# A change to a kernel

A Trainium2 kernel in raw Bass. Each change is traced through the code before it is run; then its result is given, and at the end why.

## The inputs

From the reference program:

~~~python
D_MODEL = 1024
BATCH = 1
SEQ = 256
DEPTH = 1
POOL_WIDTH = 512
POOL_WINDOWS = (2, 4, 8, 16)
POOL_GROUPS = len(POOL_WINDOWS)
POOL_GROUP_WIDTH = POOL_WIDTH // POOL_GROUPS
N_HEADS = 8
HEAD_DIM = 64
ATTN_WIDTH = N_HEADS * HEAD_DIM
N_IDX_HEADS = 4
IDX_DIM = 64
IDX_SCALE = (IDX_DIM ** -0.5) * (N_IDX_HEADS ** -0.5)
ATTN_SCALE = HEAD_DIM ** -0.5
TOPK_MAX = 256
Q_BLOCK = 128
REL_BUCKETS = 32
REL_MAX_DIST = 128
N_BRANCHES = 2
N_EXPERTS = 32
TOP_K_EXPERTS = 4
D_FF = D_MODEL
SWIGLU_LIMIT = 7.0
SWIGLU_ALPHA = 1.702
RMS_EPS = 1e-5
NEG_BIG = -1e30
SPLIT_SIZES = (POOL_WIDTH, ATTN_WIDTH, ATTN_WIDTH, ATTN_WIDTH,
               N_IDX_HEADS * IDX_DIM, IDX_DIM, N_IDX_HEADS, N_BRANCHES * D_MODEL)
D_IN = sum(SPLIT_SIZES)
kernel_name = "hybrid_pool_dsa_gated_moe_block"
_drawn_inputs = setup_inputs
def setup_inputs(seed: int = 0) -> dict:
    key = jax.random.key(seed)
    ks = jax.random.split(key, 20)
    f32 = jnp.float32
    nrm = lambda k, shape, sc: jax.random.normal(k, shape, f32) * sc
    return {
        "x": nrm(ks[0], (BATCH, SEQ, D_MODEL), 1.0),
        "mix_norm": 1.0 + nrm(ks[1], (DEPTH, D_MODEL), 0.02),
        "w_in": nrm(ks[2], (DEPTH, D_MODEL, D_IN), D_MODEL ** -0.5),
        "pool_w": nrm(ks[3], (DEPTH, POOL_GROUPS, POOL_GROUP_WIDTH, POOL_GROUP_WIDTH), POOL_GROUP_WIDTH ** -0.5),
        "pool_scale": 1.0 + nrm(ks[4], (DEPTH, POOL_WIDTH), 0.1),
        "w_branch_pool": nrm(ks[5], (DEPTH, POOL_WIDTH, D_MODEL), POOL_WIDTH ** -0.5),
        "w_branch_attn": nrm(ks[6], (DEPTH, ATTN_WIDTH, D_MODEL), ATTN_WIDTH ** -0.5),
        "rel_bias": nrm(ks[7], (REL_BUCKETS, N_HEADS), 0.5),
        "w_out": nrm(ks[8], (DEPTH, D_MODEL, D_MODEL), D_MODEL ** -0.5),
        "ffn_norm": 1.0 + nrm(ks[9], (DEPTH, D_MODEL), 0.02),
        "w_router": nrm(ks[10], (DEPTH, D_MODEL, N_EXPERTS), D_MODEL ** -0.5),
        "b_router": nrm(ks[11], (DEPTH, N_EXPERTS), 0.01),
        "w1": nrm(ks[12], (DEPTH, N_EXPERTS, D_MODEL, 2 * D_FF), D_MODEL ** -0.5),
        "b1": nrm(ks[13], (DEPTH, N_EXPERTS, 2 * D_FF), 0.01),
        "w2": nrm(ks[14], (DEPTH, N_EXPERTS, D_FF, D_MODEL), D_FF ** -0.5),
        "b2": nrm(ks[15], (DEPTH, N_EXPERTS, D_MODEL), 0.01),
        "final_norm": 1.0 + nrm(ks[16], (D_MODEL,), 0.02),
    }
def setup_inputs(seed=0):
    import zlib
    import numpy as np
    out = dict(_drawn_inputs(seed))
    spreads = {}
    factors = {'b1': 8.0, 'b2': 8.0, 'final_norm': 2.854}
    for name, (base, spread) in spreads.items():
        noise = np.random.default_rng([zlib.crc32(name.encode()), seed]).standard_normal(out[name].shape)
        drawn = base * np.exp(spread * noise) if base else spread * noise
        out[name] = __import__('jax').numpy.asarray(drawn.astype(out[name].dtype))
    for name, factor in factors.items():
        out[name] = (out[name] * factor).astype(out[name].dtype)
    return out
~~~

## The kernel

This version passes the check below. Parts that the changes do not touch are left out, as marked.

~~~python
import concourse.bass as bass
from concourse import mybir
from contextlib import ExitStack
import math
import numpy as np
P = 128
SEQ, D = 256, 1024
TB = SEQ // P
KD = D // P
HALF = 512
POOL_WINDOWS = (2, 4, 8, 16)
NH, DH = 8, 64
NIH, DI = 4, 64
TOPK = SEQ // 4
BUCKETS, MAX_DIST = 32, 128
NE, TOPE = 32, 4
F = D
LIMIT, ALPHA, EPS = 7.0, 1.702, 1e-5
NEG_BIG = -1e30
MASKED, TAKEN = -3.0e38, -3.3e38
SLOTS = 64
ROUNDS = SEQ // SLOTS
# ... lines 23 to 26 left out
SLOT = 2048
# ... lines 28 to 30 left out
ORDER = (0, 2, 1, 3)
N_PIECES = 52
P_IDX, P_Q, P_K, P_V, P_POOL, P_GATE, P_BP, P_BA, P_WO = 0, 4, 8, 12, 16, 20, 36, 40, 44
STEPS = 12
CHUNK = 2 * SLOT
CHUNKS = 6
# ... lines 37 to 49 stand in the diff
    X = mybir.AxisListType.X
    ctx = ExitStack()
    with ctx:
        def sem(name):
            return ctx.enter_context(nc.semaphore(name))
        base = -(-nc.sbuf_base // 64) * 64
# ... lines 56 to 58 left out
        def at(name, off, n, dt=f32, parts=P):
            assert off + n <= floats, (name, off + n, floats)
            return nc.alloc_sbuf_tensor_at(name, [parts, n], dt, offset=base + 4 * off)[:, :]
# ... lines 62 to 65 left out
        hs = new("hs", TB * D).rearrange("p (b d) -> p b d", b=TB)
        cst = new("cst", K_BAND)
        ident, tri = cst[:, K_ID:K_ID + P], cst[:, K_TRI:K_TRI + P]
# ... lines 69 to 72 left out
        ysh = nc.alloc_sbuf_tensor_at("ysh", [P, D], f32r, offset=base + 4 * o_gffn)[:, :].rearrange("p (c n) -> p c n", c=2)
# ... lines 74 to 82 left out
        sq, var, std, rstd = stat[:, 0:4], stat[:, 4:6], stat[:, 6:8], stat[:, 8:10]
        lsum, linv, nlmax, warm = stat[:, 10:12], stat[:, 12:14], stat[:, 14:16], stat[:, 16:18]
        hmax, nhmax, hsum, hinv = (stat[:, 20 + 4 * i:24 + 4 * i].rearrange("p (r b) -> p r b", r=2) for i in range(4))
        m8 = stat[:, 40:48]
        o_xs = top[0]
        xs = new("xs", TB * D).rearrange("p (b d) -> p b d", b=TB)
# ... lines 89 to 104 left out
        bg = at("bg", o1 + 2048, HALF, f32r)
        b2s = r1[0:2 * NE, 2560:3072]
        xgT = [r1[:, o:o + 1024].rearrange("p (k s) -> p k s", k=KD) for o in (3072, 4352)]
        gTh = at("gTh", o1 + 4096, SEQ, f32r)
        gTl = at("gTl", o1 + 7296, SEQ, f32r)
        gclip = r1[:, 5376:5888]
        act = r1[:, 5888:6400]
        actT = gclip
        assert o_xs - o_wr >= HALF
        ysl = [at("ysl0", o1 + 6400, HALF, f32r), at("ysl1", o_wr, HALF, f32r)]
        parts = r1[:, 6400:6656]
        combT = r1[0:2 * NE, 6912:7168]
        sel = at("sel", o1 + 7552, P, f32r)
        iota_r = r1[:, 7232:7296]
        o_masks = top[0]
        gfin = new("gfin", D)
# ... lines 121 to 135 left out
        eexp = rt[:, 256:320].rearrange("p (b e) -> p b e", b=2)
        comb = rt[:, 320:386].rearrange("p (b e) -> p b e", b=2)
        posn = rt[:, 386:454].rearrange("p (b e) -> p b e", b=2)
        cmax = rt[0:1, 454:455]
        uclip = rt[:, 464:976]
        b1s = rt[:, 464:1488].rearrange("p (i n) -> p i n", i=2)
# ... lines 142 to 147 stand in the diff
        ring = new("ring", FRING * SLOT).rearrange("p (r n) -> p r n", r=FRING)
        o_gates = top[0]
        gates = new("gates", TB * 2 * D).rearrange("p (i b c) -> p i b c", i=2, b=TB)
        skew = at("skew", o_gates, SEQ)[0:NH, :]
        o_split = top[0]
# ... lines 153 to 158 left out
        bu = new("bu", HALF, f32r)
        bank = [ctx.enter_context(nc.psum_tensor(f"bank{i}", [P, HALF], f32)) for i in range(8)]
        GA, UA, GATHER, YT = bank[0:4]
        YSUM = bank[4:8]
# ... lines 163 to 165 left out
        chunk_loaded = [sem(f"chunk_loaded{i}") for i in range(PLACES)]
        chunks_used = sem("chunks_used")
        high_ready, low_ready, piece_used = sem("high_ready"), sem("low_ready"), sem("piece_used")
        x_loaded = [sem(f"x_loaded{b}") for b in range(TB)]
# ... lines 170 to 176 left out
        squares_ready, var_ready, std_ready = sem("squares_ready"), sem("var_ready"), sem("std_ready")
        rstd_ready, h_ready = sem("rstd_ready"), sem("h_ready")
# ... lines 179 to 195 left out
        counts_done = sem("counts_done")
        combT_done, combT_ready = sem("combT_done"), sem("combT_ready")
        count_ready = sem("count_ready")
        sel_ready = sem("sel_ready")
        pick_ready, gather_done, xgT_ready = sem("pick_ready"), sem("gather_done"), sem("xgT_ready")
        gpick_ready, gT_done, gT_ready = sem("gpick_ready"), sem("gT_done"), sem("gT_ready")
        gclip_ready, sig_ready, act_ready = sem("gclip_ready"), sem("sig_ready"), sem("act_ready")
        uclip_ready, gu_ready = sem("uclip_ready"), sem("gu_ready")
        actT_done, actT_ready = sem("actT_done"), sem("actT_ready")
# ... lines 205 to 210 stand in the diff
        first = [
            (o_masks, END - ERING),
            (o_bias + 3 * CHUNK, END),
            (o_bias, END),
            (o_gates, END),
            (o_bias + CHUNK, END),
            (o_bias + 2 * CHUNK, END),
# ... lines 218 to 223 left out
        place = [at(f"place{i}", off, CHUNK) for i, (off, _) in enumerate(first)]
# ... lines 225 to 232 left out
        slots = plan[END - ERING:]
# ... lines 234 to 243 left out
        def _(sp):
            for b in range(TB):
                sp.dma_start(xs[:, b, :], x[b * P:(b + 1) * P, :]).then_inc(x_loaded[b], 16)
# ... lines 247 to 252 left out
            for c0, n in ((C_QI, N_IDX), (C_Q, 512), (C_K, 512), (C_V, 512), (C_POOL, 512),
                          *((C_GATE + 512 * i, 512) for i in range(4))):
                for i in range(2):
                    load(use, w_in_k[:, 4 * i:4 * i + 4, c0:c0 + n], 4, n)
                    use += 1
                    if use == 1:
                        sp.dma_start(hot, bucket_hot).then_inc(table_loaded, 16)
                        sp.dma_start(table, rel_bias).then_inc(table_loaded, 16)
# ... lines 261 to 265 left out
            def chunk(e, j, slot, loaded):
                sp.dma_start(slot, w12[e, j, :, :]).then_inc(loaded, 16)
# ... lines 268 to 279 left out
            for c in range(END):
                if c < PLACES:
                    for signal, n in former_use[c]:
                        sp.wait_ge(signal, n)
                else:
                    sp.wait_ge(chunks_used, 2 * plan[c][2] + 2)
                chunk(c // CHUNKS, c % CHUNKS, place[plan[c][0]], chunk_loaded[plan[c][0]])
            def load_group(r, g):
                for c in range(GROUP * CHUNKS):
# ... lines 289 to 305 stand in the diff
        def _(pool):
            nc.gpsimd.memset(warm, 1.0).then_inc(warm_ready, 1)
            pool.dma_start(band, consts[:, K_BAND:].rearrange("p (m t) -> p m t", t=P)).then_inc(band_loaded, 16)
            pool.dma_start(poolw, pool_w.rearrange("g c d -> c g d")).then_inc(poolw_loaded, 16)
            pool.dma_start(pscale, pool_scale).then_inc(poolw_loaded, 16)
# ... lines 311 to 317 left out
            def causal(ready, t, b, fill, done):
                n = P * (b + 1)
                pool.wait_ge(ready, b + 1)
# ... lines 321 to 325 left out
            pool.dma_start(gffn, ffn_norm.partition_broadcast(P)).then_inc(gffn_loaded, 16)
            pool.dma_start(wr, w_router.rearrange("(k p) e -> p k e", p=P)).then_inc(router_loaded, 16)
            pool.dma_start(br, b_router.partition_broadcast(P)).then_inc(router_loaded, 16)
            pool.dma_start(gcol, ffn_cols).then_inc(router_loaded, 16)
            causal(kept_ready, keepm, 1, NEG_BIG, keepm_ready)
            for n, q in enumerate(ORDER):
                half = slice(HALF * (q % 2), HALF * (q % 2 + 1))
                m = hs[:, q // 2, half]
                pool.wait_ge(gated, 4 + n + 1)
                nc.gpsimd.tensor_tensor(m, m, gates[:, 1, q // 2, half], ALU.add).then_inc(merged, 1)
            pool.wait_ge(piece_used, P_WO)
            pool.dma_start(b1s, b1.rearrange("i p n -> p i n")).then_inc(b1_loaded, 16)
            pool.dma_start(b2s, b2).then_inc(b2_loaded, 16)
            pool.wait_ge(chunks_used, gain_free)
            pool.dma_start(gfin, final_norm.partition_broadcast(P)).then_inc(gfin_loaded, 16)
        @block.scalar
        def _(a):
            a.dma_start(cst, consts[:, 0:K_BAND]).then_inc(cst_loaded, 16)
            a.dma_start(mcol, mix_cols).then_inc(mcol_loaded, 16)
            def squares(i, order):
                for n, q in enumerate(order):
                    b, c = q // 2, q % 2
                    half = slice(c * HALF, (c + 1) * HALF)
                    if i == 0:
                        a.wait_ge(x_loaded[b], 16)
                    elif i == 1:
# ... lines 352 to 360 stand in the diff
                nc.scalar.activation(std[:, b:b + 1], var[:, b:b + 1], ACT.Sqrt, scale=1.0 / D).then_inc(std_ready, 1)
            def fetch_root_table():
                nc.scalar.activation(warm[:, 0:1], warm[:, 1:2], ACT.Sqrt)
            def high(n):
                use = n // 2
# ... lines 366 to 368 left out
                nc.scalar.activation(piece_cols(wh[:, n % LOOK, :], n), ring_piece(n), ACT.Copy).then_inc(high_ready, 1)
            def normed_high():
                a.wait_ge(mcol_loaded, 16)
                for k in range(KD):
                    if k % 2 == 0:
                        a.wait_ge(tp_done, k // 2 + 1)
                    ins = nc.scalar.activation(hTh[:, k, :], bank[k // 2][:, (k % 2) * SEQ:(k % 2 + 1) * SEQ], ACT.Copy,
                                               scale=mcol[:, k:k + 1])
                    if k % 2:
                        ins.then_inc(tp_high, 1)
            def merged_high(banks):
                for j in banks:
                    a.wait_ge(tp_done, 4 + j + 1)
                    nc.scalar.activation(hTh[:, 2 * j:2 * j + 2, :],
                                         bank[j][:, :].rearrange("p (k t) -> p k t", k=2), ACT.Copy).then_inc(tp_high, 1)
            def indexer_operands():
                a.wait_ge(piece_used, P_Q)
                for half in (slice(0, DI), slice(DI, 2 * DI)):
                    nc.scalar.activation(kiT[half, :], bank[5][0:DI, 0:SEQ], ACT.Copy).then_inc(idx_ready, 1)
                nc.scalar.activation(wiT, bank[5][DI:DI + NIH, 0:SEQ], ACT.Copy).then_inc(idx_ready, 1)
                nc.scalar.activation(qiT, bank[4][:, :].rearrange("p (b t) -> p b t", b=2), ACT.Copy)\
                    .then_inc(idx_ready, 1)
            def indexer_relu():
                for b in range(TB):
                    n = P * (b + 1)
                    a.wait_ge(sc_done, b + 1)
                    if b == 0:
                        nc.scalar.activation(wi, bank[5][:, 3 * P:3 * P + TB * NIH].rearrange("p (b i) -> p b i", b=TB),
                                             ACT.Copy).then_inc(idx_ready, 1)
                    else:
                        a.wait_ge(score_ready, 1)
                    for r in range(2):
                        src = bank[4 + 2 * b + r][:, :].rearrange("p (j s) -> p j s", j=2)[:, :, 0:n]
                        nc.scalar.activation(relu[:, r, :, 0:n], src, ACT.Relu,
                                             scale=float(DI ** -0.5 * NIH ** -0.5)).then_inc(relu_ready, 1)
            def group_out(g):
                a.wait_ge(piece_used, P_Q + 4 * (g + 1))
                for b in range(2):
                    src = bank[2 * (g % 2) + b][:, :]
# ... lines 408 to 424 left out
            def mixed_high():
                a.wait_ge(poolw_loaded, 32)
                for g in range(4):
                    a.wait_ge(pool_done, 2 + g // 2 + 1)
                    nc.scalar.activation(mixh[:, g, :], bank[4 + g // 2][:, (g % 2) * SEQ:(g % 2 + 1) * SEQ], ACT.Copy,
                                         scale=pscale[:, g:g + 1]).then_inc(mix_high, 1)
# ... lines 431 to 483 left out
            nc.scalar.activation(bg, b1s[:, 0, :], ACT.Copy).then_inc(b1_high, 1)
            nc.scalar.activation(bu, b1s[:, 1, :], ACT.Copy).then_inc(b1_high, 1)
            fetch_root_table()
            squares(1, ORDER)
            for j in (2, 3):
                a.wait_ge(tp_done, 8 + j + 1)
                nc.scalar.activation(xT[:, 2 * j:2 * j + 2, :],
                                     bank[j][:, :].rearrange("p (k t) -> p k t", k=2), ACT.Copy).then_inc(tp_evac, 1)
# ... lines 492 to 494 left out
            nc.scalar.activation(parts, bank[2][:, 0:SEQ], ACT.Copy).then_inc(parts_ready, 1)
            a.wait_ge(nlmax_ready, 1)
            for b in range(TB):
                nc.scalar.activation(eexp[:, b, :], lg[:, b, 0:NE], ACT.Exp, bias=nlmax[:, b:b + 1])\
                    .then_inc(eexp_ready, 1)
            def copy_xgT(halves, h, buffer):
# ... lines 501 to 538 stand in the diff
                v.wait_ge(squares_ready, 4 * i + squares_needed)
                nc.vector.tensor_scalar(var[:, b:b + 1], sq[:, 2 * b:2 * b + 1], sq[:, 2 * b + 1:2 * b + 2], D * EPS,
                                        ALU.add, ALU.add).then_inc(var_ready, 1)
            def inverse(i, b):
# ... lines 543 to 552 stand in the diff
                                        piece_cols(wh[:, n % LOOK, :], n).bitcast(f32), ALU.subtract)\
                    .then_inc(low_ready, 1)
            def normed_low():
                v.wait_ge(mcol_loaded, 16)
                for k in range(KD):
# ... lines 558 to 564 left out
            def merged_low(banks):
                for j in banks:
                    v.wait_ge(tp_high, 4 + j + 1)
                    k = slice(2 * j, 2 * j + 2)
                    nc.vector.tensor_tensor(hTl[:, k, :], bank[j][:, :].rearrange("p (k t) -> p k t", k=2),
                                            hTh[:, k, :].bitcast(f32), ALU.subtract).then_inc(tp_low, 1)
# ... lines 571 to 695 left out
            def make_sel(e):
                for half in (slice(0, SLOTS), slice(SLOTS, 2 * SLOTS)):
                    ins = nc.vector.tensor_copy(sel[half, half], fold[half, bass.ds(e, 1)].to_broadcast([SLOTS, SLOTS]))
                ins.then_inc(sel_ready, 1)
# ... lines 700 to 727 left out
            v.wait_ge(iota_ready, 1)
            v.wait_ge(router_done, 1)
            routed = [0]
            def link(ins):
                ins.then_inc(routing, 1)
                routed[0] += 1
                v.wait_ge(routing, routed[0])
# ... lines 735 to 741 left out
            nc.vector.tensor_scalar(nlmax, top8[:, :, 0], -1.0, None, ALU.mult).then_inc(nlmax_ready, 1)
# ... lines 743 to 757 left out
            link(nc.vector.scalar_tensor_tensor(out=posn[:, :, 0:NE],
                                                in0=bank[2][:, 0:2 * NE].rearrange("p (b e) -> p b e", b=2),
                                                scalar=1.0, in1=emask, op0=ALU.add, op1=ALU.mult))
            def make_picks(e):
                for b in range(TB):
                    for i in range(2):
# ... lines 764 to 827 stand in the diff
            def transposes(src, columns, ready):
                for c in columns:
                    for b in range(TB):
                        pe.wait_ge(*ready(b, c))
                        for j in (2 * c, 2 * c + 1):
# ... lines 833 to 839 left out
            def three(o, ah, al, bh, bl, start, stop, first_in_bank=True):
                mm(o, ah, bh, start=start and first_in_bank, stop=False, skip_group_check=True)
                mm(o, ah, bl, start=False, stop=False, skip_group_check=True)
                return mm(o, al, bh, start=False, stop=stop, skip_group_check=True)
# ... lines 844 to 1003 left out
            lo, hi = slice(0, SLOTS), slice(SLOTS, 2 * SLOTS)
            def bias1(bk, t):
                mm(bk[:, :], sel, t, start=True, stop=False)
            def residual(q):
                mm(YSUM[q][:, :], ident, xs[:, q // 2, HALF * (q % 2):HALF * (q % 2 + 1)], start=True, stop=False,
                   skip_group_check=True)
# ... lines 1010 to 1019 left out
            pe.wait_ge(sel_ready, 1)
# ... lines 1021 to 1031 left out
            mm(bank[2][:, NE:2 * NE], tri, emask[:, 1, :], start=False, stop=True).then_inc(rank_done, 1)
            for b in range(TB):
                ins = mm(bank[3][:, 0:NE], ones, emask[:, b, :], start=b == 0, stop=b == 1)
            ins.then_inc(counts_done, 1)
            residual(3)
            def gather(h):
                for k in range(4):
                    d = slice((4 * h + k) * P, (4 * h + k + 1) * P)
                    for b in range(TB):
                        ins = mm(GATHER[:, k * P:(k + 1) * P], hs[:, b, d], pick[:, b, :],
                                 start=b == 0, stop=b == TB - 1)
                ins.then_inc(gather_done, 1)
            def loaded_chunk(u4, c, written_out):
                i, loads, _ = plan[c] if written_out else slots[c % ERING]
                if written_out:
                    pe.wait_ge(chunk_loaded[i], 16 * loads)
                else:
                    pe.wait_ge(chunk_loaded[i], u4 * (16 * TURNS) + 16 * (loads + c // ERING + 1 - TURNS))
                return place[i]
            def scatter(experts):
                pe.wait_ge(y_low, 2 * experts)
                for b in range(TB):
                    t = slice(b * P, (b + 1) * P)
# ... lines 1055 to 1064 stand in the diff
                own_chunk = i * CHUNKS
                for k in range(KD):
                    if i % 2 == 0 and k % 4 == 0:
                        if written_out and i == 0 and k == 4:
                            gather(1)
                        pe.wait_ge(xgT_ready, r * (2 * PAIRS + 2) + 2 * pair + k // 4 + 1)
                    if k % 2 == 0:
                        pair_k = loaded_chunk(u4, own_chunk + k // 2, written_out)
# ... lines 1073 to 1077 left out
                    ins.then_inc(chunks_used, 1)
                if written_out:
                    if i == 0:
                        pe.wait_ge(combT_ready, 2)
                        pe.wait_ge(b2_loaded, 16)
                    rows = slice((i % 2) * NE, (i % 2 + 1) * NE)
                    mm(YSUM[i][:, :], combT[rows, (i // 2) * P:(i // 2 + 1) * P], b2s[rows, :],
                       start=False, stop=True, skip_group_check=True)
                if late and i % 2 == 0 and not (written_out and i == 0):
                    scatter(u)
                if i % 2 == 0:
                    pe.wait_ge(gpick_ready, r * PAIRS + pair + 1)
# ... lines 1090 to 1095 stand in the diff
                gather(i % 2)
                pe.wait_ge(act_ready, u + 1)
                for c in range(4):
                    ins = nc.tensor.transpose(GA[:, c * P:(c + 1) * P], act[:, c * P:(c + 1) * P], ident)
                ins.then_inc(actT_done, 1)
                pe.wait_ge(sel_ready, u + 2)
                bias1(UA, bu)
                if i % 2 == 0:
# ... lines 1104 to 1109 stand in the diff
                        rows4 = loaded_chunk(u4, own_chunk + j // 2, written_out).rearrange("p (k n) -> p k n", k=4)
                    w = rows4[:, 2 * (j % 2):2 * (j % 2) + 2, :]
                    for kk in range(2):
                        k = 2 * (j - KD) + kk
                        a_k = actT[:, (k % 4) * P + (k // 4) * SLOTS:(k % 4) * P + (k // 4 + 1) * SLOTS]
                        for part, c1 in ((lo, 0), (hi, HALF)):
                            ins = mm(YT[part, :], a_k, w[:, kk, c1:c1 + HALF], start=k == 0, stop=k == KD - 1)
                    ins.then_inc(chunks_used, 1)
                bias1(GA, bg)
                if i % 2 and not late:
                    scatter(u + 1)
            pe.wait_ge(pick_ready, 1)
            gather(0)
            pe.wait_ge(routing, R_COUNT)
            for b in range(TB):
                ins = nc.tensor.transpose(bank[3][0:NE, b * P:(b + 1) * P], comb[:, b, 0:NE], ident)
# ... lines 1126 to 1144 stand in the diff
    s = np.arange(P)[:, None]
    t = np.arange(P)[None, :]
    c = np.zeros((P, N_CONST), np.float32)
    c[:, K_ID:K_ID + P] = s == t
    c[:, K_TRI:K_TRI + P] = s < t
    c[:, K_ONE:K_ONE + P] = 1.0
    c[:, K_IOTA:K_IOTA + SLOTS] = np.arange(1, SLOTS + 1)
    c[:, K_FOLD:K_FOLD + NE + 1] = s % NE == t[:, 0:NE + 1] % NE
    for g, w in enumerate(POOL_WINDOWS):
# ... lines 1154 to 1157 left out
        for i, m in enumerate(blocks):
            at = K_BAND + (3 * g + i) * P
# ... lines 1160 to 1169 left out
def kernel(x, mix_norm, w_in, pool_w, pool_scale, w_branch_pool, w_branch_attn, rel_bias, w_out, ffn_norm,
# ... lines 1171 to 1173 left out
    arrays = {
        "x": x[0], "mix_cols": mix_norm[0].reshape(KD, P).T, "w_in": w_in[0], "pool_w": pool_w[0],
        "pool_scale": pool_scale[0].reshape(4, P).T, "w_branch_pool": w_branch_pool[0],
        "w_branch_attn": w_branch_attn[0], "rel_bias": rel_bias, "w_out": w_out[0],
        "ffn_norm": ffn_norm[0], "ffn_cols": ffn_norm[0].reshape(KD, P).T,
# ... lines 1179 to 1184 stand in the diff
    }
    arrays = {f"in_{n}": np.ascontiguousarray(a) for n, a in arrays.items()}
    nc = bacc.Bacc("TRN2", target_bir_lowering=False, num_devices=1)
    args = [nc.dram_tensor(n, a.shape, mybir.dt.from_np(a.dtype), kind="ExternalInput").ap() for n, a in arrays.items()]
    out = nc.dram_tensor("out", (SEQ, D), mybir.dt.float32, kind="ExternalOutput").ap()
# ... lines 1190 to 1192 left out
~~~

## The check

Each version is built for the chip and then run in the instruction-level simulator with its race detector on. The run must end, and the outputs must be finite and agree with the reference within bounds. A version can fail by a data race, a semaphore race, a deadlock, NaN or inf, wrong values, a read of memory that it has not written, or a refusal by the build. The simulator fills memory that was never written with NaN and refuses most reads of bytes that still belong to an earlier tile.

## Change 1, to the kernel above

~~~diff
--- before.py
+++ after.py
@@ -37,13 +37,14 @@
 ERING = 8
 PLACES = 10
 GROUP = 4
+GROUPS = NE // GROUP
 PAIRS = NE // 2
 TURNS = GROUP * CHUNKS // ERING
 K_ID, K_TRI, K_ONE, K_IOTA, K_FOLD, K_BAND = 0, 128, 256, 384, 448, 488
 N_CONST = K_BAND + 12 * 128
 R_MASK, R_COMB, R_COUNT = 5, 9, 11
 def hybrid_block(nc, x, mix_cols, w_in, pool_w, pool_scale, w_bp, w_ba, rel_bias, w_out,
-                 ffn_norm, ffn_cols, w_router, b_router, w12, b1, b2, final_norm, consts, bucket_hot, out):
+                 ffn_norm, ffn_cols, w_router, b_router, w12, w2_last, b1, b2, final_norm, consts, bucket_hot, out):
     f32, f32r, i32 = mybir.dt.float32, mybir.dt.float32r, mybir.dt.int32
     ALU = mybir.AluOpType
     ACT = mybir.ActivationFunctionType
@@ -142,6 +143,9 @@
         pick = rt[:, 976:1232].rearrange("p (b s) -> p b s", b=TB)
         gpick = rt[:, 1232:1488].rearrange("p (b s) -> p b s", b=TB)
         count = at("count", o3 + 2048 + 456, 1, i32, 1)
+        gT2 = at("gT2", o_masks + D, SEQ)
+        yl = [at(f"yl{c}", o_masks + D + SEQ + c * HALF, HALF) for c in range(2)]
+        junk = at("junk", o_xs, HALF)
         o_bias = top[0]
         bias = new("bias", NH * SEQ).rearrange("p (h s) -> p h s", h=NH)
         o_ring = top[0]
@@ -205,6 +209,9 @@
         y_high, y_low, scattered = sem("y_high"), sem("y_low"), sem("scattered")
         gT_low = sem("gT_low")
         b1_high, b1_split = sem("b1_high"), sem("b1_split")
+        tail_loaded = [sem(f"tail_loaded{i}") for i in range(2)]
+        gT2_done, gT2_ready, out_ready = sem("gT2_done"), sem("gT2_ready"), sem("out_ready")
+        scaled_ready = sem("scaled_ready")
         iota_ready = sem("iota_ready")
         out_saved = sem("out_saved")
         END = GROUP * CHUNKS
@@ -289,17 +296,28 @@
                     i = slots[c % ERING][0]
                     sp.wait_ge(chunks_used, (r * NE + g * GROUP) * STEPS + 2 * (c - ERING + 1))
                     chunk(g * GROUP + c // CHUNKS, c % CHUNKS, place[i], chunk_loaded[i])
-            with sp.Fori(1, NE // GROUP) as g:
+            with sp.Fori(1, GROUPS - 1) as g:
                 load_group(0, g)
+            for c in range(GROUP * CHUNKS):
+                e, j, i = NE - GROUP + c // CHUNKS, c % CHUNKS, slots[c % ERING][0]
+                sp.wait_ge(chunks_used, (NE - GROUP) * STEPS + 2 * (c - ERING + 1))
+                if e < NE - 1 or j < CHUNKS - 3:
+                    chunk(e, j, place[i], chunk_loaded[i])
+                elif j == CHUNKS - 2:
+                    sp.dma_start(place[i], w2_last[0, :, :]).then_inc(chunk_loaded[i], 16)
+                else:
+                    src, loaded = (w12[e, j, :, :], tail_loaded[0]) if j == CHUNKS - 3 else (w2_last[1, :, :], tail_loaded[1])
+                    sp.dma_start(place[i][:, 0:SLOT], src[:, 0:SLOT]).then_inc(chunk_loaded[i], 16)
+                    sp.dma_start(place[i][:, SLOT:CHUNK], src[:, SLOT:CHUNK]).then_inc(loaded, 16)
             sp.wait_ge(count_ready, 1)
             most = sp.value_load(count[0:1, 0:1], min_val=0, max_val=SEQ)
             with sp.If(most > SLOTS):
                 with sp.Fori(1, ROUNDS) as r:
-                    with sp.Fori(0, NE // GROUP) as g:
+                    with sp.Fori(0, GROUPS) as g:
                         load_group(r, g)
             for q in range(4):
                 b, half = q // 2, slice(q % 2 * HALF, (q % 2 + 1) * HALF)
-                sp.wait_ge(h_ready, 2 * TB + q + 1)
+                sp.wait_ge((h_ready, out_ready)[q % 2], (1 - q % 2) * 2 * TB + b + 1)
                 sp.dma_start(out[b * P:(b + 1) * P, half], hs[:, b, half]).then_inc(out_saved, 16)
             sp.wait_ge(out_saved, 16 * 4)
         @block.gpsimd
@@ -352,9 +370,9 @@
                         a.wait_ge(x_ready, n + 1)
                     else:
                         a.wait_ge(scattered, 4 * PAIRS - 3 + n)
-                    nc.scalar.activation(hs[:, b, half], YSUM[q][:, :] if i == 2 else xs[:, b, half], ACT.Square,
-                                         accum_out=sq[:, q:q + 1]).then_inc(squares_ready, 1)
-                    if i != 1 and n % 2:
+                    nc.scalar.activation(junk if i == 2 else hs[:, b, half], YSUM[q][:, :] if i == 2 else xs[:, b, half],
+                                         ACT.Square, accum_out=sq[:, q:q + 1]).then_inc(squares_ready, 1)
+                    if i == 0 and n % 2:
                         root(i, b)
             def root(i, b):
                 a.wait_ge(var_ready, 2 * i + b + 1)
@@ -501,38 +519,58 @@
                 a.wait_ge(gather_done, halves)
                 nc.scalar.activation(xgT[buffer][:, 4 * h:4 * h + 4, :],
                                      GATHER[:, :].rearrange("p (k s) -> p k s", k=4), ACT.Copy).then_inc(xgT_ready, 1)
-            def experts_round(r):
-                copy_xgT(r * (2 * PAIRS + 2) + 1, 0, 0)
-                if isinstance(r, int):
-                    a.wait_ge(combT_done, 1)
-                    for half in (slice(0, NE), slice(NE, 2 * NE)):
-                        nc.scalar.activation(combT[half, :], bank[3][0:NE, 0:SEQ], ACT.Copy).then_inc(combT_ready, 1)
-                copy_xgT(r * (2 * PAIRS + 2) + 2, 1, 0)
-                with a.Fori(0, NE // GROUP) as g:
-                    for i in range(GROUP):
-                        u = r * NE + g * GROUP + i
-                        a.wait_ge(gclip_ready, u + 1)
-                        nc.scalar.activation(act, gclip, ACT.Sigmoid, scale=ALPHA).then_inc(sig_ready, 1)
-                        if i % 2 == 0:
-                            a.wait_ge(gT_done, r * PAIRS + g * (GROUP // 2) + i // 2 + 1)
-                            nc.scalar.activation(gTh, YT[:, 0:SEQ], ACT.Copy).then_inc(gT_ready, 1)
+            def expert_group(r, g, final=False):
+                for i in range(GROUP):
+                    u = r * NE + g * GROUP + i
+                    a.wait_ge(gclip_ready, u + 1)
+                    nc.scalar.activation(act, gclip, ACT.Sigmoid, scale=ALPHA).then_inc(sig_ready, 1)
+                    if i % 2 == 0:
+                        a.wait_ge(gT_done, r * PAIRS + g * (GROUP // 2) + i // 2 + 1)
+                        nc.scalar.activation(gTh, YT[:, 0:SEQ], ACT.Copy).then_inc(gT_ready, 1)
+                    if final and i == GROUP - 2:
+                        a.wait_ge(gT2_done, 1)
+                        nc.scalar.activation(gT2[0:SLOTS, :], YT[0:SLOTS, SEQ:2 * SEQ], ACT.Copy).then_inc(gT2_ready, 1)
+                        nc.scalar.activation(gT2[SLOTS:P, :], YT[SLOTS:P, 0:SEQ], ACT.Copy).then_inc(gT2_ready, 1)
+                    if not (final and i == GROUP - 1):
                         copy_xgT(r * (2 * PAIRS + 2) + g * GROUP + i + 3, i % 2, (i // 2 + 1) % 2)
-                        a.wait_ge(actT_done, u + 1)
-                        nc.scalar.activation(actT, GA[:, :], ACT.Copy).then_inc(actT_ready, 1)
-                        a.wait_ge(chunks_used, u * STEPS + STEPS)
-                        own = slice((i % 2) * SLOTS, (i % 2 + 1) * SLOTS)
-                        for c in range(2):
-                            nc.scalar.activation(ysh[own, c, :], YT[c * SLOTS:(c + 1) * SLOTS, :], ACT.Copy)\
-                                .then_inc(y_high, 1)
-            experts_round(0)
+                    a.wait_ge(actT_done, u + 1)
+                    nc.scalar.activation(actT, GA[:, :], ACT.Copy).then_inc(actT_ready, 1)
+                    if final and i == GROUP - 1:
+                        break
+                    a.wait_ge(chunks_used, u * STEPS + STEPS)
+                    own = slice((i % 2) * SLOTS, (i % 2 + 1) * SLOTS)
+                    for c in range(2):
+                        nc.scalar.activation(ysh[own, c, :], YT[c * SLOTS:(c + 1) * SLOTS, :], ACT.Copy)\
+                            .then_inc(y_high, 1)
+            copy_xgT(1, 0, 0)
+            a.wait_ge(combT_done, 1)
+            for half in (slice(0, NE), slice(NE, 2 * NE)):
+                nc.scalar.activation(combT[half, :], bank[3][0:NE, 0:SEQ], ACT.Copy).then_inc(combT_ready, 1)
+            copy_xgT(2, 1, 0)
+            with a.Fori(0, GROUPS - 1) as g:
+                expert_group(0, g)
+            expert_group(0, GROUPS - 1, final=True)
             a.wait_ge(count_ready, 1)
             most = a.value_load(count[0:1, 0:1], min_val=0, max_val=SEQ)
             with a.If(most > SLOTS):
+                copy_xgT(2 * PAIRS + 2, 1, 0)
+                for _ in range(2):
+                    nc.scalar.activation(warm[:, 0:1], warm[:, 1:2], ACT.Copy).then_inc(y_high, 1)
                 with a.Fori(1, ROUNDS) as r:
-                    experts_round(r)
+                    for h in range(2):
+                        copy_xgT(r * (2 * PAIRS + 2) + h + 1, h, 0)
+                    with a.Fori(0, GROUPS) as g:
+                        expert_group(r, g)
                 a.wait_ge(scattered, ROUNDS * 4 * PAIRS)
             fetch_root_table()
-            squares(2, range(4))
+            squares(2, (0, 2, 1, 3))
+            for b in range(TB):
+                root(2, b)
+            for b in range(TB):
+                a.wait_ge(rstd_ready, 2 * 2 + b + 1)
+                a.wait_ge(scaled_ready, 4)
+                nc.scalar.activation(hs[:, b, HALF:D], hs[:, b, HALF:D], ACT.Copy, scale=rstd[:, b:b + 1])\
+                    .then_inc(out_ready, 1)
         @block.vector
         def _(v):
             def square_sum(i, b, squares_needed):
@@ -543,10 +581,6 @@
                 v.wait_ge(std_ready, 2 * i + b + 1)
                 nc.vector.reciprocal(rstd[:, b:b + 1], std[:, b:b + 1]).then_inc(rstd_ready, 1)
                 v.wait_ge(rstd_ready, 2 * i + b + 1)
-            def result(b, c):
-                half = slice(c * HALF, (c + 1) * HALF)
-                nc.vector.scalar_tensor_tensor(out=hs[:, b, half], in0=YSUM[2 * b + c][:, :], scalar=rstd[:, b:b + 1],
-                                               in1=gfin[:, half], op0=ALU.mult, op1=ALU.mult).then_inc(h_ready, 1)
             def low(n):
                 v.wait_ge(high_ready, n + 1)
                 nc.vector.tensor_tensor(piece_cols(wl[:, n % LOOK, :], n), ring_piece(n),
@@ -764,64 +798,78 @@
                         ins = nc.vector.tensor_scalar(pick[:, b, i * SLOTS:(i + 1) * SLOTS], iota_r,
                                                       posn[:, b, bass.ds(e + i, 1)], None, ALU.is_equal)
                 ins.then_inc(pick_ready, 1)
-            def experts_round(r):
-                if not isinstance(r, int):
-                    v.wait_ge(scattered, r * (4 * PAIRS))
-                    nc.vector.tensor_scalar(iota_r, iota_r, float(SLOTS), None, ALU.add).then_inc(iota_ready, 1)
-                    v.wait_ge(iota_ready, r + 1)
-                make_picks(0)
-                if isinstance(r, int):
-                    v.wait_ge(counts_done, 1)
-                    link(nc.vector.tensor_reduce(cmax, bank[3][0:1, 0:NE], X, ALU.max))
-                    assert routed[0] == R_COUNT
-                    nc.vector.tensor_copy(count, cmax).then_inc(count_ready, 1)
-                with v.Fori(0, NE // GROUP) as g:
-                    for i in range(GROUP):
-                        e = g * GROUP + i
-                        u = r * NE + e
-                        if i % 2 == 0:
-                            v.wait_ge(gather_done, r * (2 * PAIRS + 2) + e + 2)
-                            for b in range(TB):
-                                for j in range(2):
-                                    ins = nc.vector.tensor_scalar(gpick[:, b, j * SLOTS:(j + 1) * SLOTS], iota_r,
-                                                                  posn[:, b, bass.ds(e + j, 1)],
-                                                                  comb[:, b, bass.ds(e + j, 1)],
-                                                                  ALU.is_equal, ALU.mult)
-                            ins.then_inc(gpick_ready, 1)
-                            make_picks(e + 2)
-                        v.wait_ge(chunks_used, u * STEPS + KD)
-                        nc.vector.tensor_scalar(gclip, GA[:, :], LIMIT, None, ALU.min).then_inc(gclip_ready, 1)
-                        nc.vector.tensor_scalar(uclip, UA[:, :], LIMIT, -LIMIT, ALU.min, ALU.max).then_inc(uclip_ready, 1)
-                        v.wait_ge(uclip_ready, u + 1)
-                        nc.vector.scalar_tensor_tensor(out=uclip, in0=uclip, scalar=1.0, in1=gclip,
-                                                       op0=ALU.add, op1=ALU.mult).then_inc(gu_ready, 1)
-                        v.wait_ge(sig_ready, u + 1)
-                        v.wait_ge(gu_ready, u + 1)
-                        nc.vector.tensor_tensor(act, uclip, act, ALU.mult).then_inc(act_ready, 1)
-                        make_sel(e + 1)
-                        if i % 2 == 0:
-                            v.wait_ge(gT_ready, r * PAIRS + g * (GROUP // 2) + i // 2 + 1)
-                            nc.vector.tensor_tensor(gTl, YT[:, 0:SEQ], gTh.bitcast(f32), ALU.subtract).then_inc(gT_low, 1)
-                        own = slice((i % 2) * SLOTS, (i % 2 + 1) * SLOTS)
-                        for c in range(2):
-                            v.wait_ge(y_high, 2 * u + c + 1)
-                            nc.vector.tensor_tensor(ysl[c][own, :], YT[c * SLOTS:(c + 1) * SLOTS, :],
-                                                    ysh[own, c, :].bitcast(f32), ALU.subtract).then_inc(y_low, 1)
-            experts_round(0)
+            def expert_group(r, g, final=False):
+                for i in range(GROUP):
+                    e = g * GROUP + i
+                    u = r * NE + e
+                    if i % 2 == 0:
+                        v.wait_ge(gather_done, r * (2 * PAIRS + 2) + e + 2)
+                        for b in range(TB):
+                            for j in range(2):
+                                ins = nc.vector.tensor_scalar(gpick[:, b, j * SLOTS:(j + 1) * SLOTS], iota_r,
+                                                              posn[:, b, bass.ds(e + j, 1)],
+                                                              comb[:, b, bass.ds(e + j, 1)],
+                                                              ALU.is_equal, ALU.mult)
+                        ins.then_inc(gpick_ready, 1)
+                        make_picks(e + 2)
+                    v.wait_ge(chunks_used, u * STEPS + KD)
+                    nc.vector.tensor_scalar(gclip, GA[:, :], LIMIT, None, ALU.min).then_inc(gclip_ready, 1)
+                    nc.vector.tensor_scalar(uclip, UA[:, :], LIMIT, -LIMIT, ALU.min, ALU.max).then_inc(uclip_ready, 1)
+                    v.wait_ge(uclip_ready, u + 1)
+                    nc.vector.scalar_tensor_tensor(out=uclip, in0=uclip, scalar=1.0, in1=gclip,
+                                                   op0=ALU.add, op1=ALU.mult).then_inc(gu_ready, 1)
+                    v.wait_ge(sig_ready, u + 1)
+                    v.wait_ge(gu_ready, u + 1)
+                    nc.vector.tensor_tensor(act, uclip, act, ALU.mult).then_inc(act_ready, 1)
+                    make_sel(e + 1)
+                    if i % 2 == 0:
+                        v.wait_ge(gT_ready, r * PAIRS + g * (GROUP // 2) + i // 2 + 1)
+                        nc.vector.tensor_tensor(gTl, YT[:, 0:SEQ], gTh.bitcast(f32), ALU.subtract).then_inc(gT_low, 1)
+                    if final and i == GROUP - 1:
+                        for c, bk in enumerate((UA, YT)):
+                            v.wait_ge(chunks_used, u * STEPS + KD + 2 * (c + 1))
+                            nc.vector.tensor_copy(yl[c], bk[:, :]).then_inc(y_low, 1)
+                        break
+                    own = slice((i % 2) * SLOTS, (i % 2 + 1) * SLOTS)
+                    for c in range(2):
+                        v.wait_ge(y_high, 2 * u + c + 1)
+                        nc.vector.tensor_tensor(ysl[c][own, :], YT[c * SLOTS:(c + 1) * SLOTS, :],
+                                                ysh[own, c, :].bitcast(f32), ALU.subtract).then_inc(y_low, 1)
+            make_picks(0)
+            v.wait_ge(counts_done, 1)
+            link(nc.vector.tensor_reduce(cmax, bank[3][0:1, 0:NE], X, ALU.max))
+            assert routed[0] == R_COUNT
+            nc.vector.tensor_copy(count, cmax).then_inc(count_ready, 1)
+            with v.Fori(0, GROUPS - 1) as g:
+                expert_group(0, g)
+            expert_group(0, GROUPS - 1, final=True)
             v.wait_ge(count_ready, 1)
             most = v.value_load(count[0:1, 0:1], min_val=0, max_val=SEQ)
             with v.If(most > SLOTS):
                 with v.Fori(1, ROUNDS) as r:
-                    experts_round(r)
+                    v.wait_ge(scattered, r * (4 * PAIRS))
+                    nc.vector.tensor_scalar(iota_r, iota_r, float(SLOTS), None, ALU.add).then_inc(iota_ready, 1)
+                    v.wait_ge(iota_ready, r + 1)
+                    make_picks(0)
+                    with v.Fori(0, GROUPS) as g:
+                        expert_group(r, g)
+                v.wait_ge(scattered, ROUNDS * 4 * PAIRS)
             v.wait_ge(gfin_loaded, 16)
-            square_sum(2, 0, 2)
-            inverse(2, 0)
-            result(0, 0)
+            def scaled(n, q):
+                b, half = q // 2, slice(q % 2 * HALF, (q % 2 + 1) * HALF)
+                v.wait_ge(scattered, 4 * PAIRS - 3 + n)
+                nc.vector.tensor_tensor(hs[:, b, half], YSUM[q][:, :], gfin[:, half], ALU.mult).then_inc(scaled_ready, 1)
+            for n, q in enumerate((0, 2, 1)):
+                scaled(n, q)
+            square_sum(2, 0, 3)
+            scaled(3, 3)
             square_sum(2, 1, 4)
-            result(0, 1)
-            inverse(2, 1)
-            result(1, 0)
-            result(1, 1)
+            for b in range(TB):
+                inverse(2, b)
+            v.wait_ge(scaled_ready, 4)
+            for b in range(TB):
+                nc.vector.tensor_scalar(hs[:, b, 0:HALF], hs[:, b, 0:HALF], rstd[:, b:b + 1], None, ALU.mult)\
+                    .then_inc(h_ready, 1)
         @block.tensor
         def _(pe):
             mm = nc.tensor.matmul
@@ -1055,10 +1103,52 @@
                     for c in range(2):
                         three(YSUM[2 * b + c][:, :], gTh[:, t], gTl[:, t], ysh[:, c, :], ysl[c],
                               False, True).then_inc(scattered, 1)
+            def scatter_even(experts):
+                pe.wait_ge(y_low, 2 * experts)
+                for b in range(TB):
+                    t = slice(b * P, (b + 1) * P)
+                    for c in range(2):
+                        three(YSUM[2 * b + c][:, :], gTh[lo, t], gTl[lo, t], ysh[lo, c, :], ysl[c][lo, :], False, True)
+            def last_expert():
+                u, c0 = NE - 1, (GROUP - 1) * CHUNKS
+                for k in range(KD):
+                    if k % 2 == 0:
+                        pair_k = loaded_chunk(GROUPS - 1, c0 + k // 2, False)
+                    if k == KD - 1:
+                        pe.wait_ge(tail_loaded[0], 16)
+                    w = pair_k[:, (k % 2) * SLOT:(k % 2 + 1) * SLOT]
+                    for bk, c in ((GA, 0), (UA, F)):
+                        for part, c1 in ((lo, c), (hi, c + HALF)):
+                            ins = mm(bk[part, :], xgT[(GROUP - 1) // 2 % 2][:, k, hi], w[:, c1:c1 + HALF],
+                                     start=False, stop=k == KD - 1)
+                    ins.then_inc(chunks_used, 1)
+                scatter_even(u)
+                pe.wait_ge(act_ready, u + 1)
+                for c in range(4):
+                    ins = nc.tensor.transpose(GA[:, c * P:(c + 1) * P], act[:, c * P:(c + 1) * P], ident)
+                ins.then_inc(actT_done, 1)
+                pe.wait_ge(actT_ready, u + 1)
+                for c, bk in enumerate((UA, YT)):
+                    w = loaded_chunk(GROUPS - 1, c0 + KD // 2 + c, False).rearrange("p (k n) -> p k n", k=KD)
+                    for k in range(0, KD, 2):
+                        if c and k == KD // 2:
+                            pe.wait_ge(tail_loaded[1], 16)
+                        for part, kk in ((lo, k), (hi, k + 1)):
+                            a_k = actT[:, (kk % 4) * P + (kk // 4) * SLOTS:(kk % 4) * P + (kk // 4 + 1) * SLOTS]
+                            ins = mm(bk[part, :], a_k, w[:, kk, :], start=k == 0, stop=k == KD - 2)
+                        if k % 4:
+                            ins.then_inc(chunks_used, 1)
+                pe.wait_ge(gT2_ready, 2)
+                for c in range(2):
+                    pe.wait_ge(y_low, 2 * u + c + 1)
+                    for b in range(TB):
+                        mm(YSUM[2 * b + c][:, :], gT2[:, b * P:(b + 1) * P], yl[c], start=False, stop=True,
+                           skip_group_check=True).then_inc(scattered, 1)
             def expert(r, g, i):
                 e = g * GROUP + i
-                u, u4 = r * NE + e, r * (NE // GROUP) + g
-                written_out = isinstance(g, int)
+                u, u4 = r * NE + e, r * (GROUPS) + g
+                written_out = isinstance(g, int) and g == 0
+                final = isinstance(g, int) and g == GROUPS - 1
                 late = isinstance(r, int)
                 pair = g * (GROUP // 2) + i // 2
                 own = slice((i % 2) * SLOTS, (i % 2 + 1) * SLOTS)
@@ -1090,6 +1180,10 @@
                     for b in range(TB):
                         ins = nc.tensor.transpose(YT[:, b * P:(b + 1) * P], gpick[:, b, :], ident)
                     ins.then_inc(gT_done, 1)
+                    if final and i == GROUP - 2:
+                        for b in range(TB):
+                            ins = nc.tensor.transpose(YT[lo, SEQ + b * P:SEQ + (b + 1) * P], gpick[:, b, hi], ident)
+                        ins.then_inc(gT2_done, 1)
                     pe.wait_ge(pick_ready, r * (PAIRS + 1) + pair + 2)
                 else:
                     pe.wait_ge(xgT_ready, r * (2 * PAIRS + 2) + 2 * pair + 3)
@@ -1104,6 +1198,8 @@
                     pe.wait_ge(gT_low, r * PAIRS + pair + 1)
                 else:
                     pe.wait_ge(y_low, 2 * u)
+                if final and i == GROUP - 2:
+                    pe.wait_ge(gT2_ready, 2)
                 pe.wait_ge(actT_ready, u + 1)
                 for j in range(KD, STEPS):
                     if j % 2 == 0:
@@ -1126,19 +1222,26 @@
             ins.then_inc(combT_done, 1)
             for i in range(GROUP):
                 expert(0, 0, i)
-            with pe.Fori(1, NE // GROUP) as g:
+            with pe.Fori(1, GROUPS - 1) as g:
                 for i in range(GROUP):
                     expert(0, g, i)
-            scatter(NE)
+            for i in range(GROUP - 1):
+                expert(0, GROUPS - 1, i)
+            last_expert()
             pe.wait_ge(count_ready, 1)
             most = pe.value_load(count[0:1, 0:1], min_val=0, max_val=SEQ)
             with pe.If(most > SLOTS):
+                pe.wait_ge(xgT_ready, 2 * PAIRS + 1)
+                gather(1)
+                pe.wait_ge(sel_ready, NE + 1)
+                bias1(UA, bu)
+                bias1(GA, bg)
                 with pe.Fori(1, ROUNDS) as r:
                     pe.wait_ge(pick_ready, r * (PAIRS + 1) + 1)
                     for h in range(2):
                         pe.wait_ge(xgT_ready, r * (2 * PAIRS + 2) + h)
                         gather(h)
-                    with pe.Fori(0, NE // GROUP) as g:
+                    with pe.Fori(0, GROUPS) as g:
                         for i in range(GROUP):
                             expert(r, g, i)
 def constants():
@@ -1179,6 +1282,7 @@
         "w_router": w_router[0], "b_router": b_router[0],
         "w12": np.concatenate((w1[0].reshape(NE, 4, 2, P, 2 * F).transpose(0, 1, 3, 2, 4).reshape(NE, 4, P, CHUNK),
                                w2[0].reshape(NE, 2, 4, P, D).transpose(0, 1, 3, 2, 4).reshape(NE, 2, P, CHUNK)), axis=1),
+        "w2_last": w2[0][NE - 1].reshape(KD, P, 2, HALF).transpose(2, 1, 0, 3).reshape(2, P, CHUNK),
         "b1": b1[0].reshape(NE, 4, HALF).transpose(1, 0, 2).repeat(2, axis=0).reshape(2, P, HALF),
         "b2": b2[0].reshape(NE, 2, HALF).transpose(1, 0, 2).reshape(2 * NE, HALF), "final_norm": final_norm,
         "consts": constants(), "bucket_hot": bucket_rows(),
~~~

### Trace

1. Hunks in order.
- `GROUPS = 8`; new input `w2_last`, shape [2, 128, 4096].
- New `gT2` (256 floats at `o_masks + D`), `yl[0..1]` (512 each, behind it), `junk` (512 at `o_xs`).
- New semaphores `tail_loaded[0..1]`, `gT2_done`, `gT2_ready`, `out_ready`, `scaled_ready`.
- SP: group 7 written out, split loads for expert 31; stores wait on `h_ready` or `out_ready`.
- ACT `squares`: pass 2 writes `junk`; `root` inline only for `i == 0`.
- ACT experts: final group copies YT into `gT2`, skips the last `copy_xgT` and `ysh`; new tail order `(0, 2, 1, 3)`, scaling of `hs[:, b, HALF:D]`.
- DVE: `result` removed; final group copies UA, YT into `yl`; `scaled` reads YSUM.
- PE: `scatter_even`, `last_expert`, extra transposes into `YT[lo, SEQ:]`, wait on `gT2_ready`, `scatter(NE)` removed, make-up work inside the `If`.
- Host: layout of `w2_last`.

2. SP loads of group 7. The wait is `336 + 2*(c - 7)`, the formula of `load_group`. Expert 31 has c = 18..23. j = 0..2 load whole. j = 3: first half increments `chunk_loaded`, second `tail_loaded[0]`; PE waits on it at `k == KD - 1`, which reads `SLOT:CHUNK`. j = 4 loads `w2_last[0]`. j = 5 splits; viewed `p k n` with n = 512, columns 2048.. are k = 4..7, and `tail_loaded[1]` is awaited at `c and k == 4`. Each chunk still adds exactly 16 to `chunk_loaded[i]`, so `loaded_chunk(7, 18 + ..., False)` counts hold.

3. `chunks_used` in `last_expert`: 8 increments in the first loop, then `k % 4` true at k = 2, 6 for two banks: 4. Total 12 = STEPS. DVE waits `372 + 8 + 2 = 382` before copying UA and 384 before YT, the last matmul of each bank. Does the PE overwrite UA or YT too early? `actT_ready >= 32` follows `act_ready >= 32`, which follows the `uclip` read of UA. `scatter_even(31)` waits `y_low >= 62`, after the `ysl` reads of YT for expert 30, which themselves wait `y_high` 61, 62. Both banks are free. `lo` and `hi` write different quadrants, so each `start=k == 0` clears only its own bits.

4. Values of the last expert. `w2_last[c][p, k*512 + n] = w2[k*128 + p, c*512 + n]`. Partitions `lo` sum even k, `hi` odd k. `gT2[0:64]` comes from the transpose of `gpick[:, b, hi]`, `gT2[64:128]` from `YT[64:128, 0:256]`; both hold expert 31's gates, so the K = 128 matmul adds the two partial sums. All operands are f32 in SBUF, output one bank. Expert 30 is scattered by `scatter_even` over rows `lo` only. `gpick_ready` covers the new transposes; the next writer of `gpick` is in round 1, behind `gather_done`.

5. YT around expert 30 (e = 30, pair 15). PE issues `gT_done` transposes, then two more into `YT[lo, 256:512]`, incrementing `gT2_done`. ACT copies `gTh` from `YT[:, 0:SEQ]` after `gclip_ready >= 31` and `gT_done >= 16`. Does that read meet the new writes in the bank? The semaphore chain covers only `gT_done`; the new transposes follow directly, while ACT first needs two DVE/ACT hops. Columns are disjoint, the bank and quadrants are shared: unordered, with a narrow window. Then ACT increments `gT_ready`, waits `gT2_done >= 1` and reads `YT[0:64, 256:512]` and `YT[64:128, 0:256]`. DVE reads `YT[:, 0:SEQ]` for `gTl` after `gT_ready >= 16` and `make_sel(31)`. No wait on `gT2_ready` exists on DVE. DVE's read does come after `sig_ready`, `act`, `make_sel`, so overlap depends on timing: possible.

6. `gT2` and `yl` space. They begin at `o_masks + 1024`, past `gfin`, inside what `place[0]` covers if it spans `CHUNK` from `o_masks`; it is released at `END - ERING`, long before expert 30. What else is allocated there is left out.

7. Tail counts when `most <= 64`. `scattered`: late scatters at u = 2, 4, ..., 30 give 15 × 4 = 60; `scatter_even` adds none; the final matmuls add 61..64 in order (c0,b0), (c0,b1), (c1,b0), (c1,b1), that is YSUM 0, 2, 1, 3. ACT order `(0, 2, 1, 3)` with waits 61 + n matches; so does `scaled`. `square_sum(2, 0, 3)` needs `squares_ready >= 11`: q = 0, 2, 1 done. `root(2, b)` waits `var_ready` 5, 6, both given before `inverse`. `h_ready` 5, 6 and `out_ready` 1, 2 match SP's waits. No cycle. For `i == 1`, `root` was not inline before either (`i != 1`).

8. YSUM readers in the tail. Before the change, `result(b, c)` read `YSUM[2b + c]` after `square_sum`, which waited on `squares_ready`; that wait ordered DVE behind ACT's Square of the bank. Now ACT runs `a.wait_ge(scattered, 4 * PAIRS - 3 + n)` then `activation(junk, YSUM[q], Square)`, and DVE runs `v.wait_ge(scattered, 4 * PAIRS - 3 + n)` then `tensor_tensor(hs, YSUM[q], gfin)`. n = 0: both wake at 61 and read all of bank 4. n = 1: both at 62, bank 6. n = 2: both at 63, bank 5. `scaled(3, 3)` follows `squares_ready >= 11` only, while ACT's fourth Square reads bank 7 and gives 12. ACT is idle earlier (its last work is `actT`, the count load, `fetch_root_table`); DVE's last `yl` copy precedes increment 63, so DVE may lag on the first banks, but no semaphore orders any of the four pairs. The Trainium skill, page "PSUM — Partial Sum Buffer", states that two engines on one bank and quadrant collide, ScalarE read against VectorE read included. This pair is unordered on every schedule.

9. `junk`. Four consecutive ACT Squares write the same 512 floats, separated only by waits on `scattered`, not on `squares_ready`. Earlier each wrote its own half of `hs`. This is a same-engine write-after-write with no semaphore. The skill page "VectorE: DVE Perf Modes" measures only same-engine read-after-write; on write-after-write the Trainium skill does not say. It stays a second candidate of the same kind. Whether `plan` leaves a ring place over `o_xs` is left out.

10. `hs` scaling: DVE and ACT both wait `scaled_ready >= 4` and `rstd_ready`, on disjoint halves. `hs` writes by `scaled` follow `scattered >= 61`, behind the last `gather(0)` in matmul order. The `If` path makes up `gather_done` 34, `xgT_ready` 34 and `y_high` 64; routing near 32 tokens per expert probably skips it.

11. Weighing. Counts, values and operand legality close. Open are unordered PSUM accesses: first in time the YT pairs of step 5 (possible), then the four ACT/DVE read pairs on YSUM of step 8 (unordered always, the old `squares_ready` ordering gone), then the `junk` overwrites. A pass requires the detector to accept read-against-read on a bank and the repeated `junk` writes. The forecast is a data race, a PSUM bank conflict.

Verdict before the run: it fails with a data race (chance of passing: 36 in 100).

### Result

The version failed with a data race.

~~~text
PsumBankConflict: PSUM bank conflict (core 0): Activation READ(bank3) and the earlier PE WRITE(bank3) both use PSUM bank 3, partitions 0-31, and nothing orders them: the earlier instruction is PE instruction #3024 and engine Activation is only synchronized with PE instructions through #3022.
Prior Instruction I-4589 :  PE Matmult out=[dt.float32@bank3_set+384:[[512, 64], [1, 128]]] in=[dt.float32@cst_50_set:[[488, 128], [1, 128]], dt.float32@r3_74_set+3472:[[3584, 128], [1, 64]]] start_tensor_calc=True stop_tensor_calc=True is_transpose=True tile_size=(128, 64) tile_position=(0, 0)  update:S[gT2_done]++1
Current Instruction I-1194 : ACT Activation wait:S[gT_done]>=16 out=[dt.float32r@gTh_66_set:[[256, 128], [1, 256]]] in=[dt.float32@bank3_set:[[512, 128], [1, 256]], 0, 1, 0] func=ActivationFunctionType.Copy  update:S[gT_ready]++1
~~~

## Trying a fix

Step 5 found this: `gTh` (I-1194) waits only for `gT_done` at 16, while PE's I-4589, updating `gT2_done`, still writes bank 3. ACT must await `gT2_done` first. Steps 5, 8 and 9 name kindred gaps: `gTl`, the YSUM reads and `junk`, mended likewise.

~~~diff
--- before.py
+++ after.py
@@ -371,4 +371,5 @@
                     else:
                         a.wait_ge(scattered, 4 * PAIRS - 3 + n)
+                        a.wait_ge(squares_ready, 4 * 2 + n)
                     nc.scalar.activation(junk if i == 2 else hs[:, b, half], YSUM[q][:, :] if i == 2 else xs[:, b, half],
                                          ACT.Square, accum_out=sq[:, q:q + 1]).then_inc(squares_ready, 1)
@@ -527,7 +528,8 @@
                     if i % 2 == 0:
                         a.wait_ge(gT_done, r * PAIRS + g * (GROUP // 2) + i // 2 + 1)
+                        if final and i == GROUP - 2:
+                            a.wait_ge(gT2_done, 1)
                         nc.scalar.activation(gTh, YT[:, 0:SEQ], ACT.Copy).then_inc(gT_ready, 1)
                     if final and i == GROUP - 2:
-                        a.wait_ge(gT2_done, 1)
                         nc.scalar.activation(gT2[0:SLOTS, :], YT[0:SLOTS, SEQ:2 * SEQ], ACT.Copy).then_inc(gT2_ready, 1)
                         nc.scalar.activation(gT2[SLOTS:P, :], YT[SLOTS:P, 0:SEQ], ACT.Copy).then_inc(gT2_ready, 1)
@@ -825,4 +827,6 @@
                     if i % 2 == 0:
                         v.wait_ge(gT_ready, r * PAIRS + g * (GROUP // 2) + i // 2 + 1)
+                        if final and i == GROUP - 2:
+                            v.wait_ge(gT2_ready, 2)
                         nc.vector.tensor_tensor(gTl, YT[:, 0:SEQ], gTh.bitcast(f32), ALU.subtract).then_inc(gT_low, 1)
                     if final and i == GROUP - 1:
@@ -858,5 +862,5 @@
             def scaled(n, q):
                 b, half = q // 2, slice(q % 2 * HALF, (q % 2 + 1) * HALF)
-                v.wait_ge(scattered, 4 * PAIRS - 3 + n)
+                v.wait_ge(squares_ready, 4 * 2 + n + 1)
                 nc.vector.tensor_tensor(hs[:, b, half], YSUM[q][:, :], gfin[:, half], ALU.mult).then_inc(scaled_ready, 1)
             for n, q in enumerate((0, 2, 1)):
~~~

ACT now reads bank 3 after both transpose groups, and DVE reads it after both `gT2` copies. Squares 9 to 12 order each `scaled` behind ACT's read of its YSUM bank and imply the `scattered` wait; waits for 8 to 11 order the `junk` writes. None of these signals depends on the waiting instruction, so no cycle appears. The remaining risk is a fault in left-out lines or the new memory placement that the first stop hid. Chance of passing: 82 in 100.

The patched version passed the check.

The pass confirms that no further fault shows. Moving `a.wait_ge(gT2_done, 1)` ahead of the `gTh` copy puts that copy after the `gT2` transposes. The `gTl`, YSUM and `junk` waits were not tested alone; the last may be more order than needed. Not run on a chip. Placing the `gT2` copies before `gTh` should order `gTl` as well.

## Why change 1 failed

The rule, from the message and the Trainium skill page "PSUM — Partial Sum Buffer": two engines using one bank and quadrant must be ordered, even on disjoint columns.

Before the change the `gTh` copy was safe, because PE's next write to YT followed `pe.wait_ge(gT_low, ...)`, which stands behind `gT_ready`.

A chip is harmed when the accesses overlap: the page gives `PSUM_COLLISION`, status 1004, and mostly wrong data for the reader.

The trace in hindsight. Step 5 named the reported pair, and step 11 put it first in time, but both underrated it. Step 5's "ACT first needs two DVE/ACT hops", with its "narrow window", misleads: those hops start at `chunks_used >= 368`, before PE runs `scatter(30)` and the `gT_done` transposes, so ScalarE can already stand at `gT_done >= 16`. Step 11's "(possible)" is too weak for this pair, which no semaphore orders on any schedule, and its conditions for a pass omitted it. The first run stopped here and the patched version orders the YSUM, `gTl` and `junk` accesses too, so whether the check would report them stays unsettled. Step 6, the `h_ready` values of step 7 and the `o_xs` question of step 9 rested on left-out lines; step 10's skipped `If` was a guess.

To carry over. When a change adds a PE write to spare columns of a PSUM bank just after an existing `then_inc`, list every ScalarE and VectorE reader released by that increment and check that each also waits for the new write, or that the new write waits for it. Disjoint columns do not separate two engines' accesses within one bank and quadrant.
